# A change to a kernel

A Trainium2 kernel in raw Bass. Each change is traced through the code before it is run; then its result is given, and at the end why.

## The inputs

From the reference program:

~~~python
D_MODEL = 1024
BATCH = 1
SEQ = 512
DEPTH = 1
CTX_LEN = 256
GRID_W = 64
HEAD_DIM = 64
BRANCH_WIDTH = 512
N_BRANCH = 3
A_HEADS = 8
A_KV_HEADS = 2
WINDOW = 128
B_HEADS = 8
B_KV_HEADS = 2
C_HEADS = 4
C_DK = 128
C_DV = 128
CHUNK = 64
BLOCK = 128
D_FF = 2816
CONV_W = 3
ROPE_THETA = 10000.0
AXIS_ROPE_DIM = HEAD_DIM // 2
N_MOD = 6
EPS = 1e-6
NEG_BIG = -1e30
PROJ_SIZES = (A_HEADS * HEAD_DIM, A_KV_HEADS * HEAD_DIM, A_KV_HEADS * HEAD_DIM,
              B_HEADS * HEAD_DIM, B_KV_HEADS * HEAD_DIM, B_KV_HEADS * HEAD_DIM,
              C_HEADS * C_DK, C_HEADS * C_DK, C_HEADS * C_DK, C_HEADS * C_DV, C_HEADS * C_DV,
              N_BRANCH * D_MODEL)
PROJ_WIDTH = sum(PROJ_SIZES)
DEPTH_2 = 2
N_MEM = 256
ROPE_THETA_2 = 500000.0
Q_BLOCK = 128
MLA_HEADS = 8
MLA_NOPE = 64
MLA_ROPE = 32
MLA_V = 64
MLA_Q_LORA = 384
MLA_KV_LORA = 256
SGU_GROUPS = 4
SGU_GROUP_DIM = 64
SGU_WIDTH = SGU_GROUPS * SGU_GROUP_DIM
SGU_CHUNK = 128
DIFF_HEADS = 4
DIFF_QK_DIM = 32
def setup_inputs(seed=0):
    out = dict(first_inputs(seed))
    for name, value in second_inputs(seed + 1).items():
        if name != "x":
            out[name + "_2"] = value
    return out
def setup_inputs(seed=0):
    import zlib
    import numpy as np
    out = dict(_drawn_inputs(seed))
    spreads = {}
    factors = {'norm_mix': 4.802,
     'sink_a': 8.0,
     'qn_b': 8.0,
     'kn_b': 8.0,
     'gn_c': 6.491,
     'b_dw': 4.158,
     'mla_cq_g_2': 8.0,
     'mla_ckv_g_2': 4.38,
     'diff_lam_k1_2': 4.438,
     'diff_lam_k2_2': 3.819,
     'ffn_conv_b_2': 5.833,
     'sgu_norm_g_2': 3.589,
     'sgu_b_s_2': 3.56,
     'diff_sub_g_2': 2.933}
    for name, (base, spread) in spreads.items():
        noise = np.random.default_rng([zlib.crc32(name.encode()), seed]).standard_normal(out[name].shape)
        drawn = base * np.exp(spread * noise) if base else spread * noise
        out[name] = jnp.asarray(drawn.astype(out[name].dtype))
    for name, factor in factors.items():
        out[name] = (out[name] * factor).astype(out[name].dtype)
    return out
~~~

## The kernel

This version passes the check below. Parts that the changes do not touch are left out, as marked.

~~~python
from contextlib import ExitStack
import numpy as np
import concourse.bass as bass
from concourse import mybir
F32 = mybir.dt.float32
F32R = mybir.dt.float32r
I32 = mybir.dt.int32
ALU = mybir.AluOpType
ACT = mybir.ActivationFunctionType
AX = mybir.AxisListType
P = 128
D = 1024
KT = D // P
T = 512
TB = T // P
CT = 256
CB = CT // P
ALLT = CT + T
FF = 2816
FT = FF // P
HD = 64
# ... lines 22 to 32 left out
SLAB = 16
RING = 4
# ... lines 35 to 44 left out
APART = (MOD_TILES - MOD_FIRST) * KT // SLAB + BY_DVE_SLABS
# ... lines 46 to 48 left out
for _name, _n in (("mod", MOD_TILES * KT), ("C", 16 * KT), ("A", QKV_BLOCKS), ("B", QKV_BLOCKS),
                  ("cg", 4 * KT), ("merge", KT * 3 * (KT + 4)), ("out", KT * KT), ("up", 2 * FT * KT),
                  ("down", KT * FT)):
    B1_AT[_name] = _at
    _at += _n
B1_SLABS = _at // SLAB
for _name in B1_AT:
    if _name != "mod":
        B1_AT[_name] -= APART * SLAB
WHOLE_SLABS = B1_AT["C"] // SLAB
assert WHOLE_SLABS * SLAB == B1_AT["C"]
assert _at == B1_SLABS * SLAB
RING_SLABS = B1_SLABS - APART
FRONT = B1_AT["A"] // SLAB
assert B1_AT["A"] % SLAB == 0 and B1_AT["merge"] == (FRONT + 8) * SLAB
MERGE = B1_AT["merge"] // SLAB
GATE_BLOCKS = lambda g: 12 * g
BRANCH_BLOCKS = lambda g: 12 * g + 8
MERGE_PIECES = (
    ((0, GATE_BLOCKS(0), 8), (8, GATE_BLOCKS(1), 4), (12, GATE_BLOCKS(1) + 4, 4)),
    ((0, GATE_BLOCKS(2), 8), (8, GATE_BLOCKS(3), 8)),
    ((0, GATE_BLOCKS(4), 8), (8, GATE_BLOCKS(5), 4), (12, GATE_BLOCKS(5) + 4, 4)),
    ((0, BRANCH_BLOCKS(1), 4), (4, BRANCH_BLOCKS(4), 4), (8, BRANCH_BLOCKS(2), 4), (12, BRANCH_BLOCKS(5), 4)),
# ... lines 72 to 84 stand in the diff
B2_AT["mk"], B2_AT["mv"] = B2_AT["mq"], B2_AT["mq"] + KT * KT
AT_QUERY = B2_AT["mq"] + 6 * SLAB
AT_VALUE = B2_AT["mq"] + 7 * SLAB
assert B2_AT["mk"] % SLAB == 0
for _at in (B1_AT["up"], B2_AT["up"]):
    assert _at % SLAB == 0 and 2 * KT == SLAB
SLABS = B1_SLABS + LAYERS * B2_SLABS
def columns(fields):
    at, places = 0, {}
# ... lines 94 to 110 left out
def build_program(nc, stream, xT_in, ctxT_in, memT_in, pos_in, const_in, axial_in, par1_in, par2_in, out):
    stack = ExitStack()
    with stack:
# ... lines 114 to 117 left out
        def new(scope, name, shape, dt):
            tensor = scope.enter_context(nc.sbuf_tensor(own_name(name), shape, dt))
            place[name] = nc.sbuf_base - int(np.prod(shape[1:])) * 4
            return tensor
        def sb(name, shape, dt=F32):
            return new(stack, name, shape, dt)
        def same_place(name, of, shape, dt, at=0):
            return nc.alloc_sbuf_tensor_at(own_name(name), shape, dt, offset=place[of] + at)
        first_consts, last_consts = slice(0, CONST["levels"]), slice(CONST["freq"], CONST_W)
# ... lines 127 to 135 left out
        def to_grid(scope, name):
            rest = -((nc.sbuf_base + 31) // 32 * 32) % (4 * T)
            if rest:
                scope.enter_context(nc.sbuf_tensor(name, [P, rest // 4], F32))
        to_grid(stack, "grid")
        ring = sb("ring", [P, RING, SLAB, P])
        ring_lo = same_place("ring_lo", "ring", [P, RING, SLAB, P], F32R)
# ... lines 143 to 149 left out
        bank = stack.enter_context(nc.psum_tensor("bank", [P, 8, 512], F32))
# ... lines 151 to 160 left out
        class Signal:
            def __init__(self, role, count, shares=None):
                role = shares or role
                if role not in roles:
                    roles[role] = stack.enter_context(nc.semaphore(role))
                self.sem, self.start = roles[role], used_here.get(role, 0)
                used_here[role] = self.start + count
            def at(self, n):
                return n + self.start
# ... lines 170 to 175 stand in the diff
        class Stream:
            base, fed, begun, pending, rounded, halved = 0, 0, 0, False, 0, 0
            def count(self, slab, turn=0):
                return self.base + slab + 1 + turn
            def loads(self, slab, turn=0):
                return ((self.base + slab) // RING + 1 + turn) * 16
            def begin(self, pe, block, whole):
                slab = block // SLAB
                if slab >= self.begun:
                    assert slab == self.begun
                    if whole:
                        pe.wait_ge(slab_loaded[(self.base + slab) % RING], self.loads(slab))
# ... lines 188 to 191 left out
            def slab(self, slab):
                return ring[:, (self.base + slab) % RING, :, :].rearrange("p b n -> p (b n)")
            def slab_hi(self, slab):
                return ring_hi[:, (self.base + slab) % HI, :, :].rearrange("p b n -> p (b n)")
            def round(self, act, slab, loop=None, j=0, free=False):
                g = self.base + slab + j
                turns, slabs = (0, j) if loop is None else (loop, loop * RING + j)
                act.wait_ge(slab_loaded[g % RING], self.loads(slab + j, turns))
                if loop is None and g == FRONT + 3:
# ... lines 201 to 206 stand in the diff
            def halve(self, dve, slab, loop=None, j=0):
                slabs = j if loop is None else loop * RING + j
                dve.wait_ge(slab_rounded, self.count(slab, slabs) - WHOLE_SLABS)
                lower = ring_lo[:, (self.base + slab + j) % RING, :, :].rearrange("p b n -> p (b n)")
                nc.vector.tensor_tensor(lower, self.slab(slab + j), self.slab_hi(slab + j).bitcast(F32), ALU.subtract)\
                    .then_inc(slab_split, 1)
            def round_to(self, act, slab, last):
                while self.rounded <= min(slab, last - 1):
# ... lines 215 to 220 left out
            def first_two(self, pe, slab):
                assert slab == self.begun and not self.pending
# ... lines 223 to 228 left out
            def parts(self, b, n=1):
                slab, at = divmod(b, SLAB)
                assert at + n <= SLAB
                return (ring_hi[:, (self.base + slab) % HI, at:at + n, :].rearrange("p b n -> p (b n)"),
                        ring_lo[:, (self.base + slab) % RING, at:at + n, :].rearrange("p b n -> p (b n)"))
            def mm_whole(self, pe, b, out, lhsT, start, stop):
                self.begin(pe, b, True)
                slab, at = divmod(b, SLAB)
                w = ring[:, (self.base + slab) % RING, at:at + 4, :].rearrange("p b n -> p (b n)")
# ... lines 238 to 242 left out
            def mm(self, pe, b, n, out, operand, still, start, stop):
# ... lines 244 to 246 left out
                for w, x in ((w_hi, x_hi), (w_hi, x_lo), (w_lo, x_hi)):
                    lhsT, rhs = (w, x) if still else (x, w)
                    ins = nc.tensor.matmul(out, lhsT, rhs, start=start and w is w_hi and x is x_hi, stop=stop and w is w_lo)
# ... lines 250 to 253 left out
            def feed(self, sp, last):
                upto_slab = min(last, self.begun + RING - 1)
                while self.fed < upto_slab:
                    s = self.fed
                    g = self.base + s
                    if g >= RING:
                        sp.wait_ge(slab_begun, g - RING + 2)
                    dst = ring[:, g % RING, :, :].rearrange("p b n -> p (b n)")
                    if g - FRONT in (2, 3):
                        halves = stream[FRONT + APART + 2:FRONT + APART + 6:3]
                        if g - FRONT == 2:
                            src = halves[:, :, 0:KT * P].rearrange("s p n -> p s n")
                            dst = dst.rearrange("p (s n) -> p s n", s=2)
                        else:
                            src = halves[1][:, KT * P:2 * KT * P].rearrange("p (k n) -> p k n", n=P)
                            dst = ring[:, g % RING, 1::2, :]
                            sp.dma_start(ring[:, g % RING, 0::2, :], halves[0][:, KT * P:2 * KT * P].rearrange("p (k n) -> p k n", n=P))\
                                .then_inc(half_slab_loaded, 16)
                    elif 0 <= g - FRONT < 8:
                        src = stream[g + APART + (3 if g - FRONT < 2 else 2 if g - FRONT < 6 else -6)]
                    elif 0 <= g - MERGE < len(MERGE_PIECES):
                        *others, (to, of, n) = MERGE_PIECES[g - MERGE]
                        for o_to, o_of, o_n in others:
                            o_slab, o_at = divmod(o_of, SLAB)
                            sp.dma_start(dst[:, o_to * P:(o_to + o_n) * P], stream[MERGE + APART + o_slab][:, o_at * P:(o_at + o_n) * P])\
                                .then_inc(pieces_loaded[g - MERGE], 16)
                        dst = dst[:, to * P:(to + n) * P]
                        src = stream[MERGE + APART + of // SLAB][:, of % SLAB * P:(of % SLAB + n) * P]
                    elif g < RING_SLABS:
                        src = stream[g if g < WHOLE_SLABS else g + APART]
                    else:
                        place = g + APART
                        n = (g - RING_SLABS) % B2_SLABS - MQ_FIRST
                        if 0 <= n < 6:
                            place += MQ_SLABS
                        elif n == 6:
                            place -= 6
                        elif n in (7, 8):
                            place += MQ_SLABS - 1
# ... lines 293 to 298 stand in the diff
        ws.limit, ws.rounded, ws.halved = RING_SLABS, WHOLE_SLABS, WHOLE_SLABS
        def stage(name, tensor=None, scalar=None, vector=None, gpsimd=None, sync=None):
            with nc.Block() as block:
                if tensor:
                    @block.tensor
                    def _(pe):
                        tensor(pe)
                @block.sync
# ... lines 307 to 327 left out
        class Split:
            def __init__(self, hi, lo, whole=None):
                self.whole, self.hi, self.lo, self.ready, self.waited, self.base, self.by_turns = whole, hi, lo, None, 0, 0, None
            def part(self, pe, k, cols=slice(None)):
                if self.ready is not None and k >= self.waited:
# ... lines 333 to 343 left out
        def linear(name, tiles, banks=8, sync=None, operands=(), last_split=None, norm=None, also=None, pool_also=None, pe_also=None, outs=None, busy=0, by_two=False, lead=None):
            n_act = sum(t[0] == "act" for t in tiles)
            limit = ws.limit if last_split is None else last_split
# ... lines 347 to 358 left out
            four = lead is not None or norm is not None and norm.before and norm.jobs[0]["tiles"] == KT
            def four_tiles(pe):
# ... lines 361 to 364 left out
                def part_of(n, k):
                    products = tiles[n][2]
                    slab, at = divmod(products["at"] + k, SLAB)
# ... lines 368 to 389 left out
            def tensor(pe):
# ... lines 391 to 399 left out
                while n < len(tiles):
# ... lines 401 to 416 left out
                    for k in range(kts):
                        b = products["at"] + k * width
                        for out_ap, operand in zip(outs, products["tokens"]):
                            last = ws.mm(pe, b, width, out_ap, operand(pe, k), products["still"], k == 0, k == kts - 1)
# ... lines 421 to 428 left out
                return tiles[0][2]["at"] // SLAB
# ... lines 430 to 488 left out
        def weights_still(at, kts, x, cols=slice(None), first=0):
            return dict(at=at, kts=kts, width=1, still=True, tokens=[lambda pe, k: x.part(pe, first + k, cols)])
        def weights_moving(at, kts, n, tokens):
            return dict(at=at, kts=kts, width=n, still=False, tokens=tokens)
        def act_copy(dst, func=ACT.Copy, scale=1.0):
            return lambda act, ps: nc.scalar.activation(dst, ps, func, scale=scale)
        def dve_copy(dst):
            return lambda dve, ps: nc.vector.tensor_copy(dst, ps)
        def logs_with_exps(act):
            nc.scalar.preload_act_table_set("natural_log_exp_and_others")
        def root_of_mean(act, dst, sums):
            nc.scalar.activation(dst, sums, ACT.Ln, bias=con("eps", 1), scale=1.0 / D)
            act.drain()
            return nc.scalar.activation(dst, dst, ACT.Exp, scale=-0.5)
        class Norms:
            def __init__(self, jobs, squares, scales, sync=None, loaded=None, splits=None, given=False):
                self.given = 1 if given else 0
                self.jobs, self.squares, self.scales, self.sync = jobs, squares, scales, sync
                self.loaded, self.before = loaded, splits is not None
                self.sum_banks = (6, 7) if self.before else (0, 1)
                self.starts = [sum(j["tiles"] for j in jobs[:n]) for n in range(len(jobs))]
                total = sum(j["tiles"] for j in jobs)
                self.unsquared = jobs[0]["tiles"] if given else 0
                split = sum(j["tiles"] for j in jobs if j["end"] and j["end"][0] == "split")
# ... lines 513 to 517 left out
                self.halved = (jobs[0]["tiles"] + 1) // 2 if splits and jobs[0]["tiles"] == KT and not jobs[0]["end"][3] else 0
# ... lines 519 to 532 left out
            def square(self, act, n, tiles):
# ... lines 534 to 536 left out
                for k in tiles:
                    place_of, used = self.square_at(n, k)
                    if used is not None:
                        act.wait_ge(self.square_summed.sem, self.square_summed.at(used))
                    nc.scalar.activation(place_of, j["src"](k), ACT.Square).then_inc(self.square_ready.sem, 1)
# ... lines 542 to 544 left out
                    self.square(act, 0, range(jobs[0]["tiles"]))
# ... lines 546 to 548 left out
                    more = jobs[n + 1]["tiles"] if n + 1 < len(jobs) else 0
# ... lines 550 to 555 left out
                        act.wait_ge(self.square_summed.sem, self.square_summed.at(starts[n] + j["tiles"] - self.unsquared))
# ... lines 557 to 564 left out
                        for k in range(j["tiles"]):
# ... lines 566 to 582 left out
                    for k in range(j["tiles"]):
# ... lines 584 to 586 left out
                                         start=k == 0, stop=k == j["tiles"] - 1).then_inc(self.square_summed.sem, 1)
            def vector(self, dve):
                uppers = 0
                for n, j in enumerate(self.jobs):
# ... lines 591 to 598 left out
                    for k in range(j["tiles"] + (LAG if split else 0)):
# ... lines 600 to 603 left out
                        if k < j["tiles"]:
                            dst = j["src"](k) if j["end"] and j["end"][0] == "times" else j["out"](k)
                            nc.vector.scalar_tensor_tensor(dst, j["src"](k), j["gain"](k), self.scales[:, n % 2, 0:j["cols"]],
# ... lines 607 to 620 left out
            def gpsimd(self, pool):
# ... lines 622 to 626 left out
                for n, j in enumerate(self.jobs):
                    if j["end"] and j["end"][0] == "times":
                        for k in range(j["tiles"]):
                            pool.wait_ge(self.normed.sem, self.normed.at(self.starts[n] + k + 1))
                            nc.gpsimd.tensor_tensor(j["out"](k), j["end"][1](k), j["src"](k), ALU.mult)
# ... lines 632 to 635 left out
        class PostNorm:
            def __init__(self, gain, raw, squares, scales, by_pool=True, to=None, left=0):
                if not by_pool:
                    self.pool_tiles = ()
                self.to, self.stored = to, Signal("stored", 16 * KT if to is not None else 0)
# ... lines 641 to 681 left out
            def next_sums(self, pe):
                if self.to is not None:
# ... lines 684 to 695 left out
            def next_rms(self, act):
                if self.to is not None:
# ... lines 698 to 706 left out
            def store(self, sp):
                for n in range(KT):
                    self.wait_added(sp, n)
                    sp.dma_start(self.to[:, n, :], xT[:, n, :]).then_inc(self.stored.sem, 16)
                sp.wait_ge(self.stored.sem, self.stored.at(16 * KT))
            def next_squares(self, act):
                if self.to is not None:
# ... lines 714 to 723 left out
            def vector(self, dve, second):
                dve.wait_ge(self.scale_ready.sem, self.scale_ready.at(1))
                for n in range(KT + 1):
                    if n < KT:
                        src = bank[:, n, :] if n else self.raw[:, 0, :]
                        nc.vector.scalar_tensor_tensor(self.raw[:, n, :], src, self.gain(n), self.scale, ALU.mult, ALU.mult)\
# ... lines 730 to 765 left out
        def memory_attention(name, q, k, v, x, out, work):
# ... lines 767 to 788 left out
            def tensor(pe):
# ... lines 790 to 800 left out
                def value_block(b, tb):
                    if b == 0 and tb == 0:
                        pe.wait_ge(tile_read.sem, tile_read.at(2))
                    c = slice(tb * P, (tb + 1) * P)
# ... lines 805 to 807 left out
                def beside(u):
                    while done[0] < upto[u]:
                        if done[0] < VALUES:
                            value_block(*divmod(done[0], 2))
                        else:
                            n, b = divmod(done[0] - VALUES, KT)
                            query_block(n + 2, b)
                        done[0] += 1
                def scores(u):
                    i, tb = divmod(u, TB)
# ... lines 818 to 832 left out
                def values(u):
                    i, tb = divmod(u, TB)
# ... lines 835 to 917 left out
        class Beside:
            def __init__(self, tiles, upto, turns, rounds, table=None, spare=None):
                self.tiles, self.upto, self.turns, self.rounds = tiles, upto, turns, rounds
                self.table, self.spare = table, spare
                self.blocks, self.read = 0, 0
# ... lines 923 to 926 left out
            def products(self, pe, u):
                while self.blocks < self.upto[u]:
                    m, k = divmod(self.blocks, KT)
# ... lines 930 to 934 left out
                    last = ws.mm(pe, self.tiles[m]["at"] + k, 1, bank[:, 7, :], (h_hi[:, k, :], h_lo[:, k, :]), True, k == 0, k == KT - 1)
                    if k == KT - 1:
                        last.then_inc(self.tile_done.sem, 1)
                    self.blocks += 1
            def turn(self, pe, u):
                if u in self.turns:
                    m = self.turns.index(u)
# ... lines 942 to 951 left out
            def sines(self, dve, u):
                if u in self.turns:
                    m = self.turns.index(u)
                    dve.wait_ge(self.turned.sem, self.turned.at(m + 1))
                    nc.vector.tensor_tensor(self.spare, bank[:, 7, :], self.table[:, 1, :], ALU.mult).then_inc(self.by_sin.sem, 1)
            def vector(self, dve, u):
                if u - 1 in self.turns:
                    out = self.tiles[self.turns.index(u - 1)]["out"]
# ... lines 960 to 964 left out
        def paired_attention(name, pairs, unit_of, read_out, work, beside, sink=None):
# ... lines 966 to 985 left out
            def tensor(pe):
# ... lines 987 to 994 left out
                def transposes(u, b):
# ... lines 996 to 1004 left out
                    for x in range(first, end):
                        g, j = divmod(x, units[u]["keys"])
# ... lines 1007 to 1112 left out
        def two_attentions(name, latent, dq, dk, dv, read_latent, read_diff, work, neg_lam):
# ... lines 1114 to 1133 left out
            def place_of(u):
                n, rest = divmod(u, 2 * TB)
# ... lines 1136 to 1294 left out
        def ffn(name, at, h, conv_w, conv_b, func, on_first, gated, work, norm, at_down, x, early, read_outs=(), post=None, sync=None, lead=None):
            EARLY = 2
            per_turn, rest = RING, RING + FT % RING
# ... lines 1298 to 1308 left out
            def loop(eng, body, split=None, between=None):
# ... lines 1310 to 1568 left out
        def mix_and_memory(x, post, memT, mem_hi, mem_lo, k_out, v_out, h_gain, sub_gain, sync):
# ... lines 1570 to 1597 left out
            def tensor(pe):
# ... lines 1599 to 1626 left out
                def first_tiles():
# ... lines 1628 to 1638 left out
                    for half in range(2):
                        pe.wait_ge(slab_split, ws.count(first + half) - WHOLE_SLABS)
# ... lines 1641 to 1835 left out
        def scan_branch(keys, gates, q, v, y, work):
# ... lines 1837 to 1958 left out
            def vector(dve):
# ... lines 1960 to 1969 left out
                def merge(h, l, d):
# ... lines 1971 to 1973 left out
                    def of(half, first, blocks):
# ... lines 1975 to 1978 left out
                    nc.vector.tensor_tensor(k, k, of(t_half[d], 0, nb), ALU.mult).then_inc(merged[d].sem, 1)
# ... lines 1980 to 2192 left out
        def attend(which, b, windowed, qk, k, v, work, beside):
                def unit_of(n, tb):
# ... lines 2195 to 2208 left out
                    blocks = list(range(CB)) + [CB + x for x in range(lo, hi)]
# ... lines 2210 to 2216 left out
        with ExitStack() as s:
# ... lines 2218 to 2270 left out
            tiles = [("act", T, weights_still(at + n * KT, KT, h), act_copy(cq[:, n, :], ACT.Silu)) for n in range(C_HEADS)]
            also = {}
            def row_tiles(r):
                d, n = row_of(r)
                b = at + (4 + r) * KT
                return (("dve", T, weights_still(b, KT, h), dve_copy(z[:, d, n, CT:ALLT])),
                        ("dve", CT, weights_still(b, KT, hc), dve_copy(z[:, d, n, 0:CT])))
# ... lines 2278 to 2309 left out
            norm = Norms([
                dict(src=lambda k: xT[:, k, :], tiles=KT, cols=T, ones=con("ones"), inv=1.0 / D,
                     gain=lambda k: gain_x[:, k, 0:1], out=lambda k: hT[:, k, :],
                     end=("split", split_hi, split_lo, lambda k: mod[:, k, 0:1])),
                dict(src=lambda k: ctxT[:, k, :], tiles=KT, cols=CT, ones=con("ones"), inv=1.0 / D,
# ... lines 2315 to 2318 left out
            ws.limit = after_c + RING - 1
            assert after_c % HI == HI - 1
# ... lines 2321 to 2323 left out
            work["queries"] = ring[:, (after_c + RING - 1) % RING, :, :].rearrange("p (u d a) c -> p u d (a c)", u=2, d=2)
# ... lines 2325 to 2332 left out
            ws.limit = RING_SLABS + RING
# ... lines 2334 to 2343 left out
        with ExitStack() as here:
# ... lines 2345 to 2347 left out
            with ExitStack() as f:
# ... lines 2349 to 2352 left out
                tiles = [("act", T, weights_still(F0 + n * KT, KT, h), act_copy(qkB[:, n, :])) for n in range(4)]
                for at, k in ((F0 + 4 * KT, kA), (F0 + 5 * KT, kB)):
                    tiles.append(("act", T, weights_still(at, KT, h), act_copy(k[:, CT:ALLT])))
                    tiles.append(("act", CT, weights_still(at, KT, hc), act_copy(k[:, 0:CT])))
                values = weights_moving(F0 + 6 * KT, KT, 2, [tokens(tb) for tb in range(CB + TB)])
                tiles += [("dve", 2 * P, values, dve_copy(vab[:, tb, :])) for tb in range(CB + TB)]
                tiles += [("act", T, weights_still(F0 + (8 + n) * KT, KT, h), act_copy(cg[:, n, :], ACT.Silu)) for n in range(C_HEADS)]
                CG = 14
                scan_rows = [(yc[:, n, :], None, p1("gn"), con("ones"), 1.0 / P, n) for n in range(C_HEADS)]
                query_rows = [(qkB[:, n, :], n, qn_scaled[:, :], con("ones64"), 1.0 / HD, n) for n in range(4)]
                key_rows = [(kB[:, CT:ALLT], 6, p1("kn"), con("ones64"), 1.0 / HD, 4),
                            (kB[:, 0:CT], 7, p1("kn"), con("ones64"), 1.0 / HD, 5)]
# ... lines 2365 to 2406 left out
                def turn_rows(pe, which):
                    for t in which:
                        ap, tile = turns[t]
                        if tile is not None:
# ... lines 2411 to 2460 left out
            queries = [dict(at=(FRONT + 6) * SLAB + n * KT, out=qkA[:, n, :], scale=HD ** -0.5) for n in range(4)]
# ... lines 2462 to 2468 left out
        with ExitStack() as here:
# ... lines 2470 to 2489 left out
            def gate_tile(g, at, *before):
                tiles.append(("act", T, weights_still(at, KT, h), act_copy(gates[:, g % 6, :], ACT.Sigmoid)) + before)
            def branch_tile(g, at, first):
                n, b = divmod(g, 3)
                tiles.append(("dve", T, weights_still(at, 4, ys[b]), add_branch(n, b, first, len(tiles) % 2)) +
# ... lines 2495 to 2522 left out
            def load_mod(sp):
                sp.wait_ge(x_again.sem, x_again.at(16))
                for m in range(MOD_GROUPS * KT):
# ... lines 2526 to 2528 left out
                    slab, part = divmod(m, 4)
                    sp.dma_start(mod_w[:, m % MOD_BUFFERS, :], stream[FIRST_SLABS + slab][:, part * 512:(part + 1) * 512])\
                        .then_inc(mod_loaded[m % MOD_BUFFERS].sem, 16)
            def mod_step(dve, m):
                g, k = divmod(m, KT)
# ... lines 2534 to 2568 left out
            def angles(dve, n):
                two_pi = 2 * np.pi
                parts, left = [], two_pi
                for bits in (7, 15):
                    part = np.floor(left * 2.0 ** bits) / 2.0 ** bits
                    parts.append(float(np.float32(part)))
                    left -= parts[-1]
                parts.append(float(np.float32(left)))
# ... lines 2577 to 2601 left out
            linear("out", [("dve", T, weights_still(B1_AT["out"] + n * KT, KT, merged_parts), residual(n)) for n in range(KT)],
# ... lines 2603 to 2606 left out
        def up_down(which, at, func, on_first, conv_w, conv_b, norm_of, down_out=None, post=None, work=None, sync=None, early_of=None, lead_of=None):
            with ExitStack() as here:
                gated = tmp(f"gated{which}", [P, FT, T], here)
                if work is None:
# ... lines 2611 to 2621 left out
        with ExitStack() as here:
            squares = tmp("squaresF", [P, SQUARES, T], here)
            scales = tmp("scalesF", [P, 2, T], here)
            up_down("1", B1_AT, ACT.Silu, False, col(par1, PAR1["conv_w"]), col(par1, PAR1["conv_b"]),
                    lambda h: Norms([dict(src=lambda k: xT[:, k, :], tiles=KT, cols=T, ones=con("ones"), inv=1.0 / D,
# ... lines 2627 to 2632 left out
        phase = stack.enter_context(ExitStack())
# ... lines 2634 to 2637 left out
        mix = tmp("mix", [P, KT, T], phase)
        mix_lo = same_place("mix_lo", "mix", [P, KT, T], F32R)
# ... lines 2640 to 2644 left out
        def one_norm(name, src, gain, out, tiles=KT, cols=T, ones="ones", width=D, end=None):
            return dict(src=src, tiles=tiles, cols=cols, ones=con(ones), inv=1.0 / width, gain=gain, out=out, end=end)
        class Lead:
# ... lines 2648 to 2743 left out
            def columns(self, act, dst):
                act.wait_ge(self.turned.sem, self.turned.at(1))
                nc.scalar.activation(dst, bank[:, 7, 0:TB], ACT.Copy).then_inc(self.column_ready.sem, 1)
            def times_final(self, dve, k):
                nc.vector.scalar_tensor_tensor(xT[:, k, :], xT[:, k, :], self.final_gain(k), self.first_scale, ALU.mult, ALU.mult)
        def layer_body(l, post_before):
# ... lines 2750 to 2757 left out
            with ExitStack() as here:
# ... lines 2759 to 2764 left out
                with ExitStack() as s:
# ... lines 2766 to 2768 left out
                    at = B2_AT["in"]
# ... lines 2770 to 2772 left out
                    def tokens(x, tb, first=0):
                        return lambda pe, k: x.part(pe, first + k, slice(tb * P, (tb + 1) * P))
# ... lines 2775 to 2781 left out
                    def by_scale(dst, factor):
                        return lambda dve, ps: nc.vector.scalar_tensor_tensor(dst, ps, factor, lead.scale, ALU.mult, ALU.mult)
                    def by_column(dst, tb):
                        return lambda dve, ps: nc.vector.tensor_scalar(dst, ps, in_scale[:, tb:tb + 1], None, ALU.mult)
                    tiles = [("dve", T, weights_still(at + n * KT, KT, h), by_scale(*dst)) for n, dst in enumerate(dsts)]
# ... lines 2787 to 2792 left out
                    low_square = [squares2[:, n, :] for n in range(4)] + [mix[:, 5, :]]
                    low_scale = [scales2[:, 1, :], mix[:, 4, :]]
# ... lines 2795 to 2847 left out
                    def rope_one(dve, n):
                        _, raw_ap, _, _, cos, sin = ropes[n]
                        dve.wait_ge(turned_by.sem, turned_by.at(n + 1))
                        nc.vector.tensor_tensor(mix[:, 3 + n % 2, :], bank[:, 6 + n % 2, :], sin, ALU.mult).then_inc(by_sin.sem, 1)
                        nc.vector.tensor_tensor(raw_ap, raw_ap, cos, ALU.mult)
                        dve.drain()
                        nc.vector.tensor_tensor(raw_ap, raw_ap, mix[:, 3 + n % 2, :], ALU.add)
# ... lines 2855 to 2921 left out
                    def gate_out(dve):
                        dve.wait_ge(chunks_mixed.sem, chunks_mixed.at(1))
                        for n in range(2):
                            b = p2("sgu_b", P, n * P).rearrange("p (o n) -> p o n", o=1).to_broadcast([P, TB, P])
                            nc.vector.tensor_tensor(mix[:, 4 + n, :].rearrange("p (b n) -> p b n", b=TB),
                                                    bank[:, 6 + n, :].rearrange("p (b n) -> p b n", b=TB), b, ALU.add)
                        dve.drain()
                        for n in range(2):
                            nc.vector.tensor_tensor(mix[:, 4 + n, :], mix[:, 4 + n, :], u[:, n, :], ALU.mult)
# ... lines 2931 to 2973 left out
                    linear("in2", tiles, lead=lead, banks=6, busy=3, outs=in_outs, sync=load_first if l == 0 else None, also=also,
                           pe_also={4: pe_4, 5: pe_5, 6: lead.turn, 8: low_sums, 9: lambda pe: turn_one(pe, 0),
                                    10: lambda pe: turn_one(pe, 1), 11: lambda pe: turn_one(pe, 2), 12: lambda pe: turn_one(pe, 3),
                                    16: lambda pe: turn_one(pe, 4)})
                    low_q, low_kv = Split(mix_lo[:, 0:3, :], low_lo[:, 0:3, :]), Split(mix_lo[:, 6:8, :], low_lo[:, 3:5, :])
                    tiles = [("act", T, weights_still(B2_AT["uq"] + 3 * n, 3, low_q), act_copy(q[:, n, :], scale=96 ** -0.5))
                             for n in range(8)]
                    def two_keys(m):
                        def read_out(act, ps):
# ... lines 2983 to 2989 stand in the diff
                    values_up = weights_moving(B2_AT["uv"], 2, 4, [tokens(low_kv, tb) for tb in range(TB)])
                    tiles += [("act", 512, values_up, act_copy(v[:, tb, :, :].rearrange("p h n -> p (h n)"))) for tb in range(TB)]
                    def first_beside(dve):
                        gate_scale(dve)
                        rope_one(dve, 5)
                    also = {("dve", n): lambda dve, n=n: rope_one(dve, 5 + n) for n in range(1, 8)}
                    also["dve", 0] = first_beside
                    also.update({("act", 2 + m): lambda act, m=m: rope_keys(act, m) for m in range(4)})
# ... lines 2998 to 3001 left out
                with ExitStack() as a:
# ... lines 3003 to 3008 left out
                    two_attentions("attention", units, dq, dk, dv, lambda t: mix[:, t, :], lambda n: mix[:, 6 + n, :],
                                   (two(raw, 0), two(h_spare, 0), stat, two(raw, 4), h_spare[:, 4:8, :], diff_stat), neg_lam)
            class Memory:
                def __init__(self, dst):
                    self.loaded, self.dst = Signal("memory_loaded", 16), dst
                def issue(self, sp):
                    sp.dma_start(self.dst, memT_in).then_inc(self.loaded.sem, 16)
            with ExitStack() as here:
# ... lines 3017 to 3021 left out
                mix_and_memory(Split(h_hi, mix_lo, mix), PostNorm(lambda n: p2("mix_post", 1, n), raw, squares2, scales2, by_pool=False),
                               memT, mem_hi, mem_lo, lambda j: k[:, j, :],
                               lambda half, tb: v[:, tb, 2 * half:2 * half + 2, :].rearrange("p h n -> p (h n)"),
                               lambda t: p2("mem_pre", 1, t), gain_sub, Memory(memT[:, :, :]))
                memory_attention("memory", raw, k, v, (mem_hi, mem_lo), mix,
                                 (squares2, tmp("probsT3", [P, 2, MEM], here), tmp("stat3", [P, 2, 3, 1], here)))
            memory_post = PostNorm(lambda n: p2("mem_post", 1, n), raw, squares2, scales2, left=4)
            project("mem_out", B2_AT["mo"], Split(h_hi, mix_lo, mix), memory_post)
            up_down("2", B2_AT, ACT.Gelu_apprx_tanh, True, col(par2, PAR2["conv_w"]), col(par2, PAR2["conv_b"]),
                    None,
                    post=lambda: ends.append(PostNorm(lambda n: post_gain[:, n:n + 1], raw, squares2, scales2, to=out if last else None,
                                                      left=0 if last else 4)) or ends[-1],
                    sync=None if last else load_params, work=mix[:, 0:4, :].rearrange("p (u s) n -> p u s n", u=2), early_of="mix",
                    lead_of=lambda gated: Lead(lambda t: p2("ffn_pre", 1, t), lambda m, t: gated[:, KT + t, :], scales2, post=memory_post, turns=False))
        slabs, ends = RING_SLABS, [None]
        for l in range(LAYERS):
            assert ws.begun == slabs
            ws.base, ws.fed, ws.begun, ws.rounded, ws.halved = ws.base + slabs, ws.fed - slabs, 0, ws.rounded - slabs, ws.halved - slabs
            slabs = B2_SLABS
            ws.limit = slabs + (RING if l < LAYERS - 1 else 0)
            layer_body(l, ends[-1])
def constants():
    c = np.zeros((P, CONST_W), np.float32)
    def put(name, a, at=0):
# ... lines 3046 to 3050 left out
    rot = np.zeros((P, P))
# ... lines 3052 to 3054 left out
    rot = np.zeros((P, P))
# ... lines 3056 to 3059 left out
    rot = np.zeros((P, P))
# ... lines 3061 to 3080 left out
    freq = np.zeros((P, 2), np.float32)
    inv = (THETA_2 ** (-np.arange(0, 32, 2, dtype=np.float32) / np.float32(32))).astype(np.float32)
    freq[64:96, 0] = np.tile(inv, 2)
    inv = (THETA_2 ** (-np.arange(0, 16, 2, dtype=np.float32) / np.float32(16))).astype(np.float32)
# ... lines 3085 to 3091 left out
def axial_tables():
    p, n = np.arange(P), np.arange(T)
    half = HD // 4
    inv = (THETA_1 ** (-np.arange(0, 2 * half, 2, dtype=np.float32) / np.float32(2 * half))).astype(np.float32)
    ang = np.concatenate([(n // GRID_W).astype(np.float32)[:, None] * inv, (n % GRID_W).astype(np.float32)[:, None] * inv], 1)
    ang = ang.T[(p % HD) // 2]
    return np.stack([np.cos(ang), np.sin(ang)], 1)
def weight_stream(w):
    blocks = []
    def still(m, cols, tiles=None):
        for c in cols:
            for k in range(m.shape[0] // P):
                blocks.append(m[k * P:(k + 1) * P, c])
    def padded(m, at):
        full = np.zeros((m.shape[0], P), np.float32)
        full[:, at:at + m.shape[1]] = m
        return full
    def moving(m, n):
        for c in range(0, m.shape[1], n * P):
            for k in range(m.shape[0] // P):
                for e in range(n):
                    blocks.append(m[k * P:(k + 1) * P, c + e * P:c + (e + 1) * P])
    def tiles(n, start=0):
        return [slice(start + c * P, start + (c + 1) * P) for c in range(n)]
    moving(w["w_mod"][0], 4)
    w_in = w["w_in"][0]
    pair = [np.r_[g * HD:(g + 1) * HD, (g + 4) * HD:(g + 5) * HD] for g in range(4)]
    still(w_in, tiles(12, 1536))
    moving(w_in[:, 3072:3584], 4)
    for at in (0, 768):
        still(w_in, [at + c for c in pair])
        still(w_in, [slice(at + 512, at + 640), slice(at + 640, at + 768)])
    still(w_in, tiles(4, 3584))
    for n in range(KT):
        for b in range(3):
            still(w_in, [slice(4096 + b * D + n * P, 4096 + b * D + (n + 1) * P)])
            wb = w["w_branch"][0, b]
            if b < 2:
                wb = np.concatenate([wb[c] for c in pair])
            still(wb, tiles(KT)[n:n + 1])
    still(w["w_out"][0], tiles(KT))
    def ffn_blocks(up, down):
        for n in range(FT):
            still(up, [slice(n * P, (n + 1) * P), slice(FF + n * P, FF + (n + 1) * P)])
        moving(down, KT)
    ffn_blocks(w["w_up"][0], w["w_down"][0])
    assert len(blocks) == B1_SLABS * SLAB
    for l in range(LAYERS):
        w_in = w["w_in_2"][l]
        still(w_in, tiles(5))
        still(padded(w_in[:, 640:672], 64), tiles(1))
        still(w_in, tiles(2, 672) + tiles(4, 1184))
        moving(w_in[:, 928:1184], 2)
        moving(w_in[:, 1696:1952], 2)
# ... lines 3146 to 3155 stand in the diff
        moving(w["mem_w_kv_2"][l][:, D:], 4)
        still(w["mem_w_o_2"][l], tiles(KT))
        ffn_blocks(w["ffn_w_up_2"][l], w["ffn_w_down_2"][l])
    assert len(blocks) == SLABS * SLAB
    return np.stack(blocks).reshape(SLABS, SLAB, P, P).transpose(0, 2, 1, 3).reshape(SLABS, P, SLAB * P)
def cols(v):
    return np.asarray(v).reshape(-1, P).T
def conv_cols(w):
    return np.concatenate([cols(tap) for tap in w], 1)
# ... lines 3165 to 3167 left out
def table(places, width, fields):
    t = np.zeros((P, width), np.float32)
# ... lines 3170 to 3172 left out
def host_layout(w):
# ... lines 3174 to 3176 left out
    both = np.stack([cols(w["c"][0]), cols(w["c_ctx"])], 2).reshape(P, 2 * KT)
    par1 = table(PAR1, PAR1_W, dict(
        c=both, b_mod=cols(w["b_mod"][0]), norm_mix=cols(w["norm_mix"][0]), norm_ffn=cols(w["norm_ffn"][0]),
        qn=cols(np.concatenate([w["qn_b"][0]] * 2)), kn=cols(np.concatenate([w["kn_b"][0]] * 2)),
        lb=np.concatenate([cols(w["lb_fwd"][0]), cols(w["lb_bwd"][0])], 1), gn=cols(w["gn_c"][0]),
# ... lines 3182 to 3184 left out
    for l in range(LAYERS):
        lam_init = 0.8 - 0.6 * np.exp(-0.3 * l)
        par2.append(table(PAR2, PAR2_W, dict(
            mix_pre=cols(w["mix_pre_g_2"][l]), mix_post=cols(w["mix_post_g_2"][l]), cq_g=cols(w["mla_cq_g_2"][l]),
            ckv_g=cols(w["mla_ckv_g_2"][l]), sub_g=cols(np.concatenate([w["diff_sub_g_2"][l]] * 2)),
# ... lines 3190 to 3192 left out
            lam=rows(np.concatenate([w[f"diff_lam_{n}_2"][l] for n in ("q1", "k1", "q2", "k2")])),
            lam_init=np.full((P, 1), lam_init, np.float32), one_less_lam=np.full((P, 1), 1.0 - lam_init, np.float32),
            sgu_g=rows(w["sgu_norm_g_2"][l]),
            sgu_b=np.concatenate([np.repeat(w["sgu_b_s_2"][l][2 * n:2 * n + 2], 64, 0) for n in range(2)], 1),
            sgu_w=w["sgu_w_s_2"][l].transpose(2, 0, 1).reshape(P, 4 * P))))
    return {"stream": weight_stream(w), "xT": features_first(w["x"]), "ctxT": features_first(w["ctx"]),
            "memT": features_first(w["mem_2"]), "pos": w["positions_2"], "const": constants(), "axial": axial_tables(), "par1": par1,
            "par2": np.stack(par2)}
# ... lines 3201 to 3211 left out
~~~

## The check

Each version is built for the chip and then run in the instruction-level simulator with its race detector on. The run must end, and the outputs must be finite and agree with the reference within bounds. A version can fail by a data race, a semaphore race, a deadlock, NaN or inf, wrong values, a read of memory that it has not written, or a refusal by the build. The simulator fills memory that was never written with NaN and refuses most reads of bytes that still belong to an earlier tile.

## Change 1, to the kernel above

~~~diff
--- before.py
+++ after.py
@@ -72,13 +72,15 @@
     ((0, BRANCH_BLOCKS(0), 4), (4, BRANCH_BLOCKS(3), 4), (8, GATE_BLOCKS(6), 8)))
 B2_AT = {}
 _at = 0
-for _name, _n in (("in", 16 * KT), ("uq", 8 * 3), ("uk", 4 * 2), ("uv", 4 * 2), ("unused", SLAB // 2), ("mix", KT * KT),
+for _name, _n in (("in", 16 * KT), ("uq", 8 * 3), ("uk", 8 * 2), ("uv", 4 * 2), ("mix", KT * KT),
                   ("mq", KT * KT), ("mk", KT * KT), ("mv", KT * KT), ("mo", KT * KT),
                   ("up", 2 * FT * KT), ("down", KT * FT)):
     B2_AT[_name] = _at
     _at += _n
 B2_SLABS = _at // SLAB
 assert _at == B2_SLABS * SLAB and B2_SLABS % RING == 0
+KEY_SLABS = tuple((B2_AT["uk"] + 8 * m) // SLAB for m in range(2))
+assert all((B2_AT["uk"] + 8 * m) // SLAB == (B2_AT["uk"] + 8 * m + 7) // SLAB for m in range(2))
 KV_SLABS = 2 * KT * KT // SLAB
 MQ_SLABS = KT * KT // SLAB
 MQ_FIRST = B2_AT["mq"] // SLAB
@@ -170,6 +172,7 @@
         slab_loaded = [stack.enter_context(nc.semaphore(f"slab_loaded{r}")) for r in range(RING)]
         half_slab_loaded = stack.enter_context(nc.semaphore("half_slab_loaded"))
         pieces_loaded = [stack.enter_context(nc.semaphore(f"pieces_loaded{m}")) for m in range(len(MERGE_PIECES))]
+        keys_loaded = [stack.enter_context(nc.semaphore(f"keys_loaded{m}")) for m in range(2)]
         slab_begun = stack.enter_context(nc.semaphore("slab_begun"))
         slab_rounded = stack.enter_context(nc.semaphore("slab_rounded"))
         slab_split = stack.enter_context(nc.semaphore("slab_split"))
@@ -201,6 +204,9 @@
                     act.wait_ge(half_slab_loaded, 16)
                 if loop is None and 0 <= g - MERGE < len(MERGE_PIECES):
                     act.wait_ge(pieces_loaded[g - MERGE], 16 * (len(MERGE_PIECES[g - MERGE]) - 1))
+                layer, at = divmod(g - RING_SLABS, B2_SLABS)
+                if loop is None and layer >= 0 and at in KEY_SLABS:
+                    act.wait_ge(keys_loaded[KEY_SLABS.index(at)], 64 * (layer + 1))
                 if not free and g >= WHOLE_SLABS + HI:
                     act.wait_ge(slab_begun, self.count(slab, slabs) + (1 - HI))
                 nc.scalar.activation(self.slab_hi(slab + j), self.slab(slab + j), ACT.Copy).then_inc(slab_rounded, 1)
@@ -293,6 +299,16 @@
                         elif 9 <= n < KV_SLABS + MQ_SLABS:
                             place -= KV_SLABS
                         src = stream[place]
+                        if n + MQ_FIRST in KEY_SLABS:
+                            half = KEY_SLABS.index(n + MQ_FIRST)
+                            first = (B2_AT["uk"] + 8 * half) % SLAB
+                            for head in range(4):
+                                of = src[:, (first + 2 * head) * P:(first + 2 * head + 2) * P].rearrange("p (k n) -> p k n", k=2)
+                                to = first + 4 * (1 - half) + head // 2 * 2
+                                sp.dma_start(ring[:, g % RING, to:to + 2, head % 2 * HD:head % 2 * HD + HD], of[:, :, 0:HD])\
+                                    .then_inc(keys_loaded[half], 16)
+                            rest = slice(4 * half * P, (SLAB - 4 + 4 * half) * P)
+                            dst, src = dst[:, rest], src[:, rest]
                     sp.dma_start(dst, src).then_inc(slab_loaded[g % RING], 16)
                     self.fed += 1
         ws = Stream()
@@ -2983,7 +2999,7 @@
                             nc.scalar.activation(k[0:HD, 2 * m, :], ps[0:HD, :], ACT.Copy)
                             return nc.scalar.activation(k[0:HD, 2 * m + 1, :], ps[HD:P, :], ACT.Copy)
                         return read_out
-                    tiles += [("act", T, weights_still(B2_AT["uk"] + 2 * m, 2, low_kv), two_keys(m)) for m in range(4)]
+                    tiles += [("act", T, weights_still(B2_AT["uk"] + 4 + m // 2 * 4 + m % 2 * 2, 2, low_kv), two_keys(m)) for m in range(4)]
                     def rope_keys(act, m):
                         for n in (2 * m, 2 * m + 1):
                             nc.scalar.activation(k[HD:P, n, :], low[HD:P, 5, :], ACT.Copy)
@@ -3146,10 +3162,9 @@
         uq, ukv = w["mla_w_uq_2"][l], w["mla_w_ukv_2"][l]
         for h in range(8):
             still(padded(uq[:, h * 96:(h + 1) * 96], 0), tiles(1))
-        for h in range(0, 8, 2):
-            still(np.concatenate([ukv[:, e * P:e * P + 64] for e in (h, h + 1)], 1), tiles(1))
+        for h in range(8):
+            still(padded(ukv[:, h * P:h * P + 64], 0), tiles(1))
         moving(np.concatenate([ukv[:, h * P + 64:(h + 1) * P] for h in range(8)], 1), 4)
-        blocks.extend([np.zeros((P, P), np.float32)] * (SLAB // 2))
         still(w["w_mix_out_2"][l], tiles(KT))
         still(w["mem_w_q_2"][l], tiles(KT))
         still(w["mem_w_kv_2"][l], tiles(KT))
~~~

### Trace

1. The hunks in order.
- B2 table: "uk" grows from 8 to 16 blocks, "unused" (8) goes; `KEY_SLABS` and an assert are new.
- Two semaphores `keys_loaded0/1`.
- `round`: ScalarE waits on `keys_loaded` before rounding a key slab.
- `feed`: four extra DMAs per key slab into `ring`, and the main DMA is cut to 12 blocks.
- Key tiles: a new `at` expression, operand `low_kv` unchanged.
- `weight_stream`: eight padded key matrices instead of four paired ones; the zero blocks go.

2. Table by numbers. "in" is 0..127, "uq" 128..151, "uk" 152..167, "uv" 168..175, "mix" from 176. The old sum 24+8+8+8 is 48 and the new one 24+16+8 is 48, so "mix" stays at 176 = 11*16 and every later start, `B2_SLABS` included, is unchanged. `KEY_SLABS` is (152//16, 160//16) = (9, 10). The assert compares 9 with 159//16 = 9, and 10 with 167//16 = 10. It holds.

3. Host blocks. `still(padded(ukv[:, h*P:h*P+64], 0), tiles(1))` has 256 rows, so it appends two blocks per head: k=0, then k=1, with data in columns 0..63 and zeros in 64..127. Eight heads give 16. The values call `moving(..., 4)` over 512 columns gives 2*4 = 8. The layer count is kept, so `assert len(blocks) == SLABS * SLAB` holds. Stream slab 9 holds uq in 0..7 and heads 0..3 in 8..15; slab 10 holds heads 4..7 in 0..7 and values in 8..15.

4. Does `feed` pick the right source slab? `MQ_FIRST` is 240//16 = 15, so slabs 9 and 10 have n = -6 and -5. No `place` branch (0..5, 6, 7, 8, 9 and up) takes them; `src = stream[g + APART]` is the plain slab. B1 slabs never reach this arm, because `elif g < RING_SLABS` precedes it.

5. Slab 9, half 0: `first` = 152 % 16 = 8.
- head 0: source blocks 8,9, columns 0:64; `to` = 8+4+0 = 12, columns 0:64.
- head 1: source 10,11; `to` = 12, columns 64:128.
- head 2: source 12,13; `to` = 14, columns 0:64.
- head 3: source 14,15; `to` = 14, columns 64:128.
- `rest` = slice(0, 12*P), blocks 0..11.
Slab 10, half 1: `first` = 0; heads 4,5 go to blocks 0,1 and heads 6,7 to 2,3; `rest` = slice(4*P, 16*P), blocks 4..15.
Each slab is therefore written in full, each byte once. No two unordered DMAs overlap, and no part keeps stale bytes when ScalarE rounds the whole slab. Blocks 8..11 of slab 9 and 4..7 of slab 10 hold finite padded copies that nothing multiplies.

6. Are the DMA operands legal? The destination `ring[:, g % RING, to:to + 2, 0:64]` is [128, 2, 64] and `of[:, :, 0:HD]` is [128, 2, 64], both F32, with partitions in dim 0 and later steps inside the row. The runs are 256 bytes, two per partition, far below the 65,535 descriptors per engine that the Trainium skill ("DMA: Bandwidth & Descriptors") gives as the SP limit. No cast and no PSUM are involved. Shapes agree for the cut main DMA too: both sides are sliced by `rest`.

7. Could the new DMAs overwrite a slot still in use? They are issued after `sp.wait_ge(slab_begun, g - RING + 2)` in the same iteration, since that wait stands before `dst` is formed. For layer 0 slab 9, the wait is for slab 6's begin count, which is the successor of slab 5, the slot's former tenant. The increment lines are partly left out, but these writes sit behind the very wait that protects the main DMA to the same slot.

8. Does the reader see all five DMAs? `round` first waits `slab_loaded[g % RING]` at `loads`, and the main DMA still adds exactly 16 once, so that arithmetic is intact. Then comes `act.wait_ge(keys_loaded[...], 64 * (layer + 1))`. Four DMAs add 64 per layer, so 64 is met only when all four have delivered their full 16; no intermediate value is used. With base = `RING_SLABS`, slab 9 gives divmod (0, 9) and waits 64; in layer 1, base is `RING_SLABS + B2_SLABS`, divmod gives (1, 9) and waits 128. B1 slabs give a negative layer and skip. A prefetched slab 0..3 of the next layer is not in `KEY_SLABS`.

9. Could layer 1 increments meet the layer 0 wait? Layer 1's DMAs need `slab_begun` far past layer 0's slab 9, and its matmuls use weights that ScalarE rounded after passing the 64 wait. The layer 0 wait is therefore past before layer 1 adds anything. `keys_loaded[1]` counts only slab 10, so the two slabs do not share a count.

10. Other readers: is there one that skips `keys_loaded`? `halve` on VectorE waits `slab_rounded` at the slab's count, which ScalarE's activation increments after both load waits. PE reads `ring_hi` and `ring_lo`, produced by those two. The `whole` path, which waits only `slab_loaded`, belongs to slabs below `WHOLE_SLABS`, in B1. The `loop is None` guard is a question for the loops, but those are in `ffn`: "up" starts at block 496, slab 31, so slabs 9 and 10 are outside them.

11. Tile addresses: 152 + 4 + m//2*4 + m%2*2 gives 156, 158, 160, 162, that is slab 9 at 12 and 14, slab 10 at 0 and 2. Tile m reads k=0 at its first block and k=1 at its second, matching `to` + k. Columns 0:64 are head 2m and 64:128 head 2m+1, and `two_keys` copies `ps[0:HD]` to head 2m and `ps[HD:P]` to 2m+1. The matrices equal the old paired ones. Values at 168: `parts` sees at = 8 then 12, with 12+4 <= 16.

12. Does the earlier slab change hang anything? Slab 10 now begins at tile 10 (m=2) instead of tile 12. `begin` demands `slab == self.begun`: slab 9 begins inside the uq tiles (block 144), 152..155 are skipped within slab 9, and slab 10 comes next at 160, so the assert holds. Slab 10's load needs only slab 7 begun. Rounding it waits for `count + 1 - HI`; the `HI` value and `linear`'s interleaving are left out, but the tile addresses feed it in rising order. The new ScalarE wait depends only on DMAs issued before the main DMA that ScalarE already awaits, so it adds no cycle. Slab 11 still begins at "mix".

13. Resources: no SBUF or PSUM grows. Two semaphores are added; the total cannot be formed from the printed lines. In `round`, `layer` and `at` are fresh locals, as are `half`, `head`, `first` and `rest` in `feed`.

14. Weighing. The riskiest new access is ScalarE's rounding of ring slabs 9 and 10 while four separate DMAs fill the key blocks; `act.wait_ge(keys_loaded[KEY_SLABS.index(at)], 64 * (layer + 1))` closes it, with `slab_begun` closing the overwrite side. Packing, addresses and counts agree. What remains is the unseen schedule inside `linear` and the semaphore total. The forecast is that the version will pass.

Verdict before the run: it passes the check (chance of passing: 91 in 100).

### Result

The version passed the check. It also gave the right result on a Trainium2 chip.

## Why change 1 passed

A near version read memory that it had not written, or went out of bounds:

~~~text
RuntimeError: Attempt to read data for sbuf tensor ring (id: 16) accessed memory that's potentially conflicting with
  - ring_lo_49 (line 127, 
~~~

From that version to this one:

~~~diff
--- before.py
+++ after.py
@@ -173,5 +173,5 @@
         half_slab_loaded = stack.enter_context(nc.semaphore("half_slab_loaded"))
         pieces_loaded = [stack.enter_context(nc.semaphore(f"pieces_loaded{m}")) for m in range(len(MERGE_PIECES))]
-        keys_loaded = stack.enter_context(nc.semaphore("keys_loaded"))
+        keys_loaded = [stack.enter_context(nc.semaphore(f"keys_loaded{m}")) for m in range(2)]
         slab_begun = stack.enter_context(nc.semaphore("slab_begun"))
         slab_rounded = stack.enter_context(nc.semaphore("slab_rounded"))
@@ -207,5 +207,5 @@
                 layer, at = divmod(g - RING_SLABS, B2_SLABS)
                 if loop is None and layer >= 0 and at in KEY_SLABS:
-                    act.wait_ge(keys_loaded, 64 * (2 * layer + KEY_SLABS.index(at) + 1))
+                    act.wait_ge(keys_loaded[KEY_SLABS.index(at)], 64 * (layer + 1))
                 if not free and g >= WHOLE_SLABS + HI:
                     act.wait_ge(slab_begun, self.count(slab, slabs) + (1 - HI))
@@ -305,8 +305,8 @@
                             for head in range(4):
                                 of = src[:, (first + 2 * head) * P:(first + 2 * head + 2) * P].rearrange("p (k n) -> p k n", k=2)
-                                to = first + head // 2 * 2
+                                to = first + 4 * (1 - half) + head // 2 * 2
                                 sp.dma_start(ring[:, g % RING, to:to + 2, head % 2 * HD:head % 2 * HD + HD], of[:, :, 0:HD])\
-                                    .then_inc(keys_loaded, 16)
-                            rest = slice((SLAB - first - 8) * P, (SLAB - first) * P)
+                                    .then_inc(keys_loaded[half], 16)
+                            rest = slice(4 * half * P, (SLAB - 4 + 4 * half) * P)
                             dst, src = dst[:, rest], src[:, rest]
                     sp.dma_start(dst, src).then_inc(slab_loaded[g % RING], 16)
@@ -3000,5 +3000,5 @@
                             return nc.scalar.activation(k[0:HD, 2 * m + 1, :], ps[HD:P, :], ACT.Copy)
                         return read_out
-                    tiles += [("act", T, weights_still(B2_AT["uk"] + m // 2 * 8 + m % 2 * 2, 2, low_kv), two_keys(m)) for m in range(4)]
+                    tiles += [("act", T, weights_still(B2_AT["uk"] + 4 + m // 2 * 4 + m % 2 * 2, 2, low_kv), two_keys(m)) for m in range(4)]
                     def rope_keys(act, m):
                         for n in (2 * m, 2 * m + 1):
~~~

The easiest break is a gap in the slab. ScalarE rounds all 16 blocks of `self.slab(slab + j)`, so every byte must be freshly loaded, used or not. Here the key DMAs fill blocks 12 to 15 of slab 9 and `rest` covers 0 to 11. In slab 10 they fill 0 to 3 and `rest` covers 4 to 15.

The near version had `to = first + head // 2 * 2` and `rest = slice((SLAB - first - 8) * P, (SLAB - first) * P)`. With `first` 8, the keys went to 8 to 11 and `rest` to 0 to 7, so 12 to 15 got nothing. With `first` 0, 4 to 7 got nothing. The slot's previous slab had left its lower parts there through `ring_lo`, an alias of `ring`. The message reports just such a read of `ring` conflicting with `ring_lo_49`. The reading instruction is likely the rounding activation, since the message does not name it. The deciding rule comes from the check and the message: most reads of bytes that still belong to an earlier tile are refused.

Arrival is covered by one full-count wait for the main DMA and 64 for the four key DMAs. The Trainium skill's DMA page says that only the full 16 of each means all data landed. Reuse of the slot is covered by `sp.wait_ge(slab_begun, g - RING + 2)`, which precedes all five DMAs.

The trace in hindsight. The forecast was right. Step 5 decided it by adding the key blocks and `rest` to 16 in both slabs, which is exactly what the near version lacked. Step 8 closed arrival and step 11 the addresses 156, 158, 160 and 162. Step 7 left the `slab_begun` increments unseen, and step 12 left `HI` and the interleaving inside `linear` unseen; step 13 could not total the semaphores. The pass settles the build, the semaphore total and the simulated schedule; the separate chip run gave the right result.

To carry over. When one whole-slab DMA into a reused ring slot is split into several, add up the blocks that all pieces write and compare them with what the next reader reads, including blocks that no matmul uses.
